# A change to a kernel

A Trainium2 kernel in Tile. Each change is traced through the code before it is run; then its result is given, and at the end why.

## The inputs

From the reference program:

~~~python
D_MODEL = 1024
BATCH = 1
SEQ = 1024
DEPTH = 1
NSA_HEADS = 8
NSA_GROUPS = 2
NSA_HPG = NSA_HEADS // NSA_GROUPS
NSA_DH = 64
CMP_STRIDE = 16
CMP_LEN = 2 * CMP_STRIDE
CMP_HIDDEN = 128
SEL_BLOCK = 64
SEL_TOPK = 16
WINDOW = 512
NSA_QBLOCK = 64
FORCE_BONUS = 1e4
RET_HEADS = 8
RET_DK = 64
RET_DV = 64
RET_CHUNK = 128
ROPE_BASE = 10000.0
D_FF = 2816
EPS = 1e-6
NEG = -1e30
NSA_QW = NSA_HEADS * NSA_DH
NSA_KVW = NSA_GROUPS * NSA_DH
RET_QW = RET_HEADS * RET_DK
RET_VW = RET_HEADS * RET_DV
IN_WIDTHS = [NSA_QW, NSA_KVW, NSA_KVW, NSA_KVW, NSA_KVW, NSA_KVW, NSA_KVW, 3 * NSA_HEADS,
             RET_QW, RET_QW, RET_VW, RET_VW, D_MODEL, D_MODEL]
IN_W = sum(IN_WIDTHS)
kernel_name = "hybrid_nsa_retention_macaron_adaln"
_drawn_inputs = setup_inputs
def setup_inputs(seed: int = 0) -> dict:
    key = jax.random.key(seed)
    ks = jax.random.split(key, 26)
    f32 = jnp.float32
    L, D = DEPTH, D_MODEL
    def nrm(k, shape, s):
        return jax.random.normal(k, shape, f32) * s
    return {
        "x": nrm(ks[0], (BATCH, SEQ, D), 1.0),
        "c": nrm(ks[1], (BATCH, D), 1.0),
        "ada_w": nrm(ks[2], (L, D, 9 * D), D ** -0.5),
        "ada_b": nrm(ks[3], (L, 9 * D), 0.01),
        "norm1_w": 1.0 + nrm(ks[4], (L, D), 0.02),
        "ffn1_w_in": nrm(ks[5], (L, D, 2 * D_FF), D ** -0.5),
        "ffn1_w_out": nrm(ks[6], (L, D_FF, D), D_FF ** -0.5),
        "norm2_w": 1.0 + nrm(ks[7], (L, D), 0.02),
        "w_in": nrm(ks[8], (L, D, IN_W), D ** -0.5),
        "cmp_k_pe": nrm(ks[9], (L, CMP_LEN, NSA_DH), 0.1),
        "cmp_k_w1": nrm(ks[10], (L, CMP_LEN * NSA_DH, CMP_HIDDEN), (CMP_LEN * NSA_DH) ** -0.5),
        "cmp_k_w2": nrm(ks[11], (L, CMP_HIDDEN, NSA_DH), CMP_HIDDEN ** -0.5),
        "cmp_v_pe": nrm(ks[12], (L, CMP_LEN, NSA_DH), 0.1),
        "cmp_v_w1": nrm(ks[13], (L, CMP_LEN * NSA_DH, CMP_HIDDEN), (CMP_LEN * NSA_DH) ** -0.5),
        "cmp_v_w2": nrm(ks[14], (L, CMP_HIDDEN, NSA_DH), CMP_HIDDEN ** -0.5),
        "ret_norm_w": 1.0 + nrm(ks[15], (L, RET_VW), 0.02),
        "w_nsa_up": nrm(ks[16], (L, NSA_QW, D), NSA_QW ** -0.5),
        "w_ret_up": nrm(ks[17], (L, RET_VW, D), RET_VW ** -0.5),
        "w_out": nrm(ks[18], (L, D, D), D ** -0.5),
        "norm3_w": 1.0 + nrm(ks[19], (L, D), 0.02),
        "ffn2_w_in": nrm(ks[20], (L, D, 2 * D_FF), D ** -0.5),
        "ffn2_w_out": nrm(ks[21], (L, D_FF, D), D_FF ** -0.5),
        "final_norm_w": 1.0 + nrm(ks[22], (D,), 0.02),
    }
def setup_inputs(seed=0):
    import zlib
    import numpy as np
    out = dict(_drawn_inputs(seed))
    spreads = {}
    factors = {'ada_b': 4.023,
     'norm1_w': 6.464,
     'norm2_w': 5.112,
     'cmp_k_pe': 75.323,
     'cmp_v_pe': 43.816,
     'ret_norm_w': 25.144,
     'norm3_w': 23.668,
     'final_norm_w': 22.243}
    for name, (base, spread) in spreads.items():
        noise = np.random.default_rng([zlib.crc32(name.encode()), seed]).standard_normal(out[name].shape)
        drawn = base * np.exp(spread * noise) if base else spread * noise
        out[name] = __import__('jax').numpy.asarray(drawn.astype(out[name].dtype))
    for name, factor in factors.items():
        out[name] = (out[name] * factor).astype(out[name].dtype)
    return out
~~~

## The kernel

This version passes the check below. Parts that the changes do not touch are left out, as marked.

~~~python
import itertools
import math
from contextlib import ExitStack
import numpy as np
import concourse.bass as bass
import concourse.tile as tile
from concourse import mybir
F32 = mybir.dt.float32
F32R = mybir.dt.float32r
AF = mybir.ActivationFunctionType
ALU = mybir.AluOpType
AX = mybir.AxisListType
PSUM = bass.MemoryType.PSUM
DRAM = bass.MemoryType.DRAM
P = 128
T = 1024
D = 1024
KD = D // P
NT = T // P
H2 = 512
F = 2816
NF = F // P
EPS = 1e-6
LAG = 500
REG1 = 4
WF = (4, 4)
WM = (3, 3)
LB = 2
RB = 2
FN = "po"
PG = (9, 8, 0)
MN = 0
BW = 6
BP = 5
RI = 1
RG = 2
RK = 2
XC = 5
W0 = 4
KS = 1
W1 = 1
# ... lines 42 to 47 stand in the diff
PREF = ("raw", "u0h", "u0l", "u1h", "u1l")
REG2 = 2
NS = 3
HP = None
TD = 1
PD = 1
SUBP = 1
PN = 0
PB = ((0, 1), (1, 1), (0, 2), (1, 2), (0, 0), (1, 0))
NL = 2
LATE = 3
FILL = ((6, 5, 4), (6, 5, 3, 2, 1, 0), (6, 5, 4, 3, 2, 1), (7, 6, 5, 4, 3))
SL = 300
PL = 1
X1, X2 = 2, 4
NPT = 3
def drain(*gens):
    for g in gens:
        for _ in g:
            pass
def weave(main, fill, n):
    done = 0
    for i, _ in enumerate(main, 1):
        while done < i * n:
            next(fill, None)
            done += 1
def f32(ap):
    return ap.bitcast(F32)
class Layer:
    def __init__(self, ctx, tc, ins, out):
        self.ctx, self.tc, self.nc, self.I, self.out = ctx, tc, tc.nc, ins, out
    def setup(self):
        nc, I = self.nc, self.I
        const = self.ctx.enter_context(self.tc.tile_pool(name="const", bufs=1))
        self.const = const
        self.ident = const.tile([P, P], F32, name="ident")
        nc.sync.dma_start(self.ident, I["k_ident"])
        self.ones = const.tile([P, P], F32, name="ones")
        nc.vector.memset(self.ones, 1.0)
        self.eps = const.tile([P, 1], F32, name="eps")
        nc.vector.memset(self.eps, EPS)
        self.junk = const.tile([P, 1], F32, name="junk")
        self.cols = const.tile([P, 104], F32, name="cols")
        self.silu_c = const.tile([P, KD], F32, name="silu_c")
        self.mod = const.tile([P, 72], F32, name="mod")
        self.ab = const.tile([P, 9, KD], F32, name="ab")
    def columns(self, pool, ps):
        nc, I = self.nc, self.I
        rows = pool.tile([P, P], F32, name="ada_acc", bufs=1)
        nc.scalar.dma_start(rows[80:88, :], I["c"].rearrange("o (j p) -> (o j) p", p=P))
        nc.scalar.dma_start(rows[0:72, :], I["ada_b"].rearrange("o (j p) -> (o j) p", p=P))
        nc.scalar.dma_start(rows[72:80, :], I["norm1_w"].rearrange("o (j p) -> (o j) p", p=P))
        pt = ps.tile([P, H2], F32, name="po")
        nc.tensor.transpose(pt[:, :88], rows[:88, :], self.ident[:88, :88])
        nc.vector.tensor_copy(self.cols[:, :88], pt[:, :88])
        nc.scalar.activation(self.silu_c, self.cols[:, 80:88], AF.Silu)
    def more_columns(self, ps):
        nc = self.nc
        rows = self.tmp.tile([P, P], F32, name="t1", bufs=2)
        for i, n in enumerate(("norm2_w", "norm3_w")):
            nc.sync.dma_start(rows[8 * i:8 * i + 8, :], self.I[n].rearrange("o (j p) -> (o j) p", p=P))
        pt = ps.tile([P, H2], F32, name="po")
        nc.tensor.transpose(pt[:, :16], rows[:16, :], self.ident[:16, :16])
        nc.vector.tensor_copy(self.cols[:, 80:96], pt[:, :16])
    def scale_pair(self, e, pool, ps):
        nc = self.nc
        w = pool.tile([P, KD, 2 * P], F32, name="fw", bufs=4)
        aw = self.I["ada_w"][0].rearrange("(k p) n -> p k n", p=P)
        nc.sync.dma_start(w, aw[:, :, D + 2 * e * P:D + 2 * (e + 1) * P])
        yield
        acc = self.tmp.tile([P, 2 * P], F32, name="t2", bufs=2)
        for k in range(KD):
            s = self.silu_c[:, k:k + 1]
            if k == 0:
                nc.vector.tensor_scalar(acc, w[:, k, :], s, None, op0=ALU.mult)
            else:
                nc.vector.scalar_tensor_tensor(acc, w[:, k, :], s, acc, op0=ALU.mult, op1=ALU.add)
        pm = ps.tile([P, H2], F32, name="pm")
        for i in range(2):
            nc.tensor.matmul(pm[:, i:i + 1], acc[:, i * P:(i + 1) * P], self.ones[:, 0:1], start=True, stop=True)
        m = self.mod[:, 8 + 2 * e:10 + 2 * e]
        nc.vector.tensor_add(m, pm[:, 0:2], self.cols[:, 8 + 2 * e:10 + 2 * e])
        nc.vector.scalar_tensor_tensor(self.ab[:, 1, 2 * e:2 * e + 2], m, 1.0, self.cols[:, 72 + 2 * e:74 + 2 * e],
                                       op0=ALU.add, op1=ALU.mult)
    def shift(self, pool):
        nc = self.nc
        acc = None
        for k in range(0, KD, 2):
            w = pool.tile([P, 2, D], F32, name="fw", bufs=4)
            nc.sync.dma_start(w, self.I["ada_w"][0].rearrange("(k p) n -> p k n", p=P)[:, k:k + 2, 0:D])
# ... lines 138 to 140 left out
            if acc is not None:
                (nc.vector if k == KD - 2 else nc.gpsimd).tensor_add(a, a, acc)
            acc = a
        return acc
    def ada(self, j, pool, ps):
        nc = self.nc
        acc = pool.tile([P, D], F32, name="ada_acc", bufs=1)
        for k in range(KD):
            w = self.W.tile([P, D], F32, name="raw", bufs=self.wr)
            nc.sync.dma_start(w, self.I["ada_w"][0, k * P:(k + 1) * P, j * D:(j + 1) * D])
            s = self.silu_c[:, k:k + 1]
            if k == 0:
                nc.vector.tensor_scalar(acc, w, s, None, op0=ALU.mult)
            else:
                nc.vector.scalar_tensor_tensor(acc, w, s, acc, op0=ALU.mult, op1=ALU.add)
        m = pool.tile([P, KD], F32, name="ada_m", bufs=2)
        for g in range(2):
            pm = ps.tile([P, 4, P], F32, name="po")
            for i in range(4):
                nc.tensor.transpose(pm[:, i, :], acc[:, (4 * g + i) * P:(4 * g + i + 1) * P], self.ident)
            nc.vector.tensor_reduce(m[:, 4 * g:4 * g + 4], pm, axis=AX.X, op=ALU.add)
        self.ada_end(j, m)
    def ada_end(self, j, pm):
# ... lines 164 to 167 left out
        if kind == 1:
            nc.vector.scalar_tensor_tensor(self.ab[:, j, :], m, 1.0, self.cols[:, 72 + 8 * i:80 + 8 * i],
                                           op0=ALU.add, op1=ALU.mult)
        elif kind == 2:
            nc.vector.tensor_scalar(self.ab[:, j, :], m, 1.0 if i == 1 else 0.5, None, op0=ALU.mult)
    def load_x(self, pool, ps, hf, state, xb, junk):
# ... lines 174 to 177 left out
        for t in range(4 * hf, 4 * hf + 4):
            x = xb[:, t - 4 * hf, :]
            nc.sync.dma_start(x, self.I["x"][0, t * P:(t + 1) * P, :])
# ... lines 181 to 190 left out
    def squares(self, d, hf, pool, state):
        nc = self.nc
        h = self.hT[d][:, hf * H2:(hf + 1) * H2]
        if hf not in state:
# ... lines 195 to 227 left out
    def norm_u(self, i, hf, u, d, bc, shift=True, pool_lo=2):
        nc = self.nc
        s = slice(hf * H2, (hf + 1) * H2)
        a = self.ab[:, 3 * i + 1, d:d + 1]
        uh, ul = u[hf][0][:, d, :], u[hf][1][:, d, :]
        t = self.tmp.tile([P, H2], F32, name="tn", bufs=2)
        nc.vector.scalar_tensor_tensor(t, self.hT[d][:, s], a, bc, op0=ALU.mult, op1=ALU.mult)
# ... lines 235 to 258 left out
    def weights(self, src, shape):
        raw = self.W.tile(shape, F32, name="raw", bufs=self.wr)
        i = self.nc.sync.dma_start(raw, src)
# ... lines 262 to 273 left out
    def combine(self, u, pool, us, first):
        nc = self.nc
        T2, T3, T4 = [tuple(pool.tile([P, 4, H2], F32R, name="t%d%s" % (i, x)) for x in "hl") for i in (2, 3, 4)]
# ... lines 277 to 300 left out
    def wset(self, src, ca, cb, pool):
        nc = self.nc
        raw = []
        for c in (ca, cb):
            raw.append(self.W.tile([P, KD, P], F32, name="raw", bufs=self.wr))
            nc.sync.dma_start(raw[-1], src[:, :, c:c + P])
# ... lines 307 to 314 left out
        a1, a2 = put(a)
# ... lines 316 to 322 left out
        s1, s2 = put(s)
        s3, s4 = put(r)
        b2, = put(b[:, 4:8])
        return a1, a2, s4, b2, s1, s2, s3
    def wset_n(self, src, ca, cb, pool):
        nc = self.nc
        n = 2 * P
        def load(r, c):
            t = self.W.tile([P, 4, n], F32, name="raw", bufs=self.wr)
            nc.sync.dma_start(t, src[:, 4 * r:4 * r + 4, c:c + n])
# ... lines 333 to 339 left out
        b1, b2, a1, a2 = load(0, cb), load(1, cb), load(0, ca), load(1, ca)
        s1, s2 = [pool.tile([P, 4, n], F32, name="S", bufs=2) for _ in range(2)]
        ws = {1: put(a1), 2: put(a2)}
        nc.gpsimd.tensor_add(s1, b1, b2)
        nc.gpsimd.tensor_sub(s2, s1, a1)
        ws[6] = put(s2)
        nc.gpsimd.tensor_sub(b1, a1, b1)
        ws[7] = put(b1)
        ws[4] = put(b2)
        ws[5] = put(s1)
        nc.gpsimd.tensor_sub(s2, a2, s2)
# ... lines 351 to 388 left out
    def set_t(self, src, ca, cb, us, pool, sink):
        ws = self.wset(src, ca, cb, pool)
# ... lines 391 to 395 left out
    def set_n(self, src, ca, cb, us, pool, sink):
        ws = self.wset_n(src, ca, cb, pool)
# ... lines 398 to 411 left out
    def hidden(self, src, f, us, pool):
        nc = self.nc
        last = []
        def sink(n, hf, t):
# ... lines 416 to 425 left out
            nc.sync.dma_start(self.d_g[f, :, hf * H2:(hf + 1) * H2], g)
        drain(self.set_t(src, f * P, F + f * P, us, pool, sink))
    def ffn(self, i, w_in, w_out, u, state, reg, first=None, norms=(), then=iter(()), side=()):
# ... lines 429 to 433 left out
        def gated(pp, hf, f, bias=None):
# ... lines 435 to 441 left out
            nc.sync.dma_start(self.d_g[f, :, hf * H2:(hf + 1) * H2], sa)
# ... lines 443 to 456 left out
        def seven():
            for d in range(KD):
                nc.sync.dma_start(self.d_h[d], self.hT[d])
            self.c_h.close()
            pool = self.pool(c_s, "seven%d" % i, "right")
            us = []
            comb = self.combine(u, pool, us, pool)
            next(comb)
            return pool, us, comb
        fs = range(2)
        if first is not None:
            next(first)
            ws = []
            for f in fs:
                ws.append(load(f))
                next(first)
            pps = [self.psA.tile([P, 2, H2], F32, name="s") for f in fs]
            pps = [[pp[:, x, :] for x in range(2)] for pp in pps]
            blocks(first, pps, ws)
            next(first)
            p1 = [self.psO.tile([P, H2], F32, name="po") for x in range(2)]
            for p, w in zip(p1, ws[0]):
                self.mm_u(p, w, u, 1)
            bhl = next(first)
            hp = self.tc.high_priority()
            hp.__enter__()
            pb = self.psO.tile([P, 4, P], F32, name="po")
            for x, w in enumerate(ws[0] + ws[1]):
                for q in range(2):
                    for k in range(KD):
                        nc.tensor.matmul(pb[0:2, x, :], bhl[:, k, :], w[q][:, k, :],
                                         start=q == 0 and k == 0, stop=q == 1 and k == KD - 1)
            rows = self.tmp.tile([P, 4, P], F32, name="t1", bufs=2)
            nc.scalar.copy(rows[0:2], pb[0:2])
            for x in range(4):
                nc.tensor.transpose(pb[:, x, 0:2], rows[0:2, x, :], self.ident[:2, :2])
            bias = self.normp.tile([P, 4], F32, name="bias")
            nc.vector.tensor_reduce(bias, pb[:, :, 0:2], axis=AX.X, op=ALU.add)
            hp.__exit__(None, None, None)
            p2 = [self.psO.tile([P, H2], F32, name="po")]
            self.mm_u(p2[0], ws[1][0], u, 1)
            for x, (f, pp) in enumerate(zip(fs, pps)):
                gated(pp, 0, f, bias[:, 2 * x:2 * x + 2])
            gated(p1, 1, 0, bias[:, 0:2])
            p2.append(self.psO.tile([P, H2], F32, name="po"))
            self.mm_u(p2[1], ws[1][1], u, 1)
            gated(p2, 1, 1, bias[:, 2:4])
            drain(first)
            pool, us, comb = seven()
        else:
            self.sub = nc.gpsimd
            ws = [load(f) for f in fs]
            self.sub = nc.vector
            pps = [[self.psO.tile([P, H2], F32, name="po") for x in range(2)] for f in fs]
            blocks(norms[0], pps, ws)
            drain(*norms)
            pool, us, comb = seven()
            for pp, f in zip(pps, fs):
                gated(pp, 0, f)
            for wab, f in zip(ws, fs):
                plain(wab, 1, f)
        for f in range(2, reg):
            wab = load(f)
            for hf in range(2):
                plain(wab, hf, f)
        drain(comb)
        for f in range(reg, NF):
            self.hidden(wi, f, us, pool)
            if side and (f - reg) % 2 == SD:
                side.pop(0)()
        c_s.close()
        self.open_h("hT_%d" % i)
        c_a = ExitStack()
        pool = self.pool(c_a, "acc%d" % i, "right")
        acc = {q: pool.tile([P, 4, H2], F32, name="acc%d" % q) for q in (1, 6, 7, 5)}
        acc = {q: [a[:, d, :] for d in range(4)] for q, a in acc.items()}
        slots = []
        for x in SLOTS:
            if x == "raw":
                t = self.W.tile([P, 2, H2], F32, name=x, bufs=self.wr)
# ... lines 537 to 545 stand in the diff
            prs.append([(o + k, o + m + k) for k in range(m)])
            o += 2 * m
        chunks = prs
        have = have or {}
        todo = []
        for c, prs in enumerate(chunks):
            groups = [("a1", "b11"), ("a2", "b21"), ("b1", "b2", "s1", "b12"), ("b22",)]
            if c == len(chunks) - 1:
                groups.append(groups.pop(1))
            for names in groups:
# ... lines 556 to 576 stand in the diff
                    nc.sync.dma_start(self.hT[d][:, hf * H2:(hf + 1) * H2], self.d_h[d, :, hf * H2:(hf + 1) * H2])
                    continue
                if key in have:
                    continue
                take(key)
                if src is not None:
                    nc.sync.dma_start(have[key][1], src)
        def take(key):
            x = 0
            if key[0] == len(chunks) - 1:
                late = key[2] in ("a2", "b22")
                x = min(range(len(free)), key=lambda x: (free[x][0].startswith("u0") == late, x))
            have[key] = free.pop(x)
        unit, done = [0], []
        def ops(c, k, q):
            g = lambda n: have[c, k, n][1]
            drop = lambda n: free.append(have.pop((c, k, n)))
            ren = lambda a, b: have.__setitem__((c, k, b), have.pop((c, k, a)))
            pool = nc.gpsimd
            if q == 5:
                pool.tensor_add(g("s1"), g("b1"), g("b2"))
                pool.tensor_sub(g("b11"), g("b12"), g("b11"))
                ren("b11", "t1")
            elif q == 7:
                pool.tensor_sub(g("b1"), g("a1"), g("b1"))
                ren("b1", "s3")
                pool.tensor_sub(g("b12"), g("b22"), g("b12"))
                ren("b12", "t3")
            elif q == 6:
                pool.tensor_sub(g("s1"), g("s1"), g("a1"))
                ren("s1", "s2")
                pool.tensor_sub(g("t1"), g("b22"), g("t1"))
                ren("t1", "t2")
                drop("a1")
            n = {1: ("a1", "b11"), 2: ("a2", "b21"), 3: ("s4", "b22"), 4: ("b2", "t4"), 5: ("s1", "t1"),
                 6: ("s2", "t2"), 7: ("s3", "t3")}[q]
            w = self.W.tile([P, 2, 2, H2], F32R, name="wp", bufs=self.wb)
            u = unit[0]
            unit[0] += 1
            res = []
            for x in range(2):
                nc.scalar.copy(w[:, x, 0], g(n[x]))
                eng = pool if u % SPN == SPN - 1 and x == 0 else nc.vector
                eng.tensor_sub(w[:, x, 1], g(n[x]), f32(w[:, x, 0]))
                res.append((w[:, x, 0], w[:, x, 1]))
            done.append((c, k, q))
            if q in (2, 6) and (c, k, 8 - q) in done:
                pool.tensor_sub(g("b21"), g("b21"), g("t2"))
                ren("b21", "t4")
                pool.tensor_sub(g("a2"), g("a2"), g("s2"))
                ren("a2", "s4")
                drop("s2")
                drop("t2")
            if q in (3, 4, 7):
                for x in n:
                    drop(x)
            return res
        def res(r, hf, d, x, end=False):
            self.residual(i, 4 * r + d, hf, x)
            if end:
                self.squares(4 * r + d, hf, self.normp, state)
        def post(q, d, p, c, last):
            A = {x: acc[x][d] for x in acc}
            if q in (2, 3, 4):
                res(q == 4, q == 3, d, p, last)
                return
            if q == 6 and last:
                res(1, 0, d, p)
                nc.scalar.copy(A[1], p)
                return
            if c == 0:
                nc.scalar.copy(A[q], p)
            else:
                nc.vector.tensor_add(A[q], A[q], p)
            if not last:
                return
# ... lines 653 to 657 left out
            elif q == 7:
# ... lines 659 to 662 left out
        def second(d):
            A = {x: acc[x][d] for x in acc}
# ... lines 665 to 669 left out
        for c, prs in enumerate(chunks):
            last = c == len(chunks) - 1
            m = len(prs)
            for j, q in enumerate((1, 5, 7, 6, 2, 4, 3) if last else (1, 2, 5, 7, 6, 4, 3)):
                if (len(chunks) - 1 - c + j) % 2 == 0:
# ... lines 675 to 682 left out
                if q == 3 and last and m <= self.wb:
                    xs = [ops(c, k, q) for k in range(m)]
                    for d in range(4):
# ... lines 686 to 688 left out
                        next(then, None)
                        next(then, None)
# ... lines 691 to 701 left out
                if last and q == 4:
                    next(then, None)
                    for d in range(4, KD):
                        self.squares(d, 1, self.normp, state)
                elif last and q == 6:
                    for d in range(4):
                        second(d)
    def residual(self, i, d, hf, po):
        h = self.hT[d][:, hf * H2:(hf + 1) * H2]
        self.nc.vector.scalar_tensor_tensor(h, po, self.ab[:, 3 * i + 2, d:d + 1], h, op0=ALU.mult, op1=ALU.add)
# ... lines 712 to 744 left out
    def compress(self, keep, pool):
# ... lines 746 to 750 left out
        for b, n in enumerate("kv"):
            kst = pool.tile([P, 2, T], F32, name="kst", bufs=1)
            src = self.d_c[b].rearrange("(g d) t -> d g t", g=2)
            nc.sync.dma_start(kst[0:64], src)
            nc.sync.dma_start(kst[64:128, :, 0:T - 1], src[:, :, 1:T])
            w1 = pool.tile([P, 16, P], F32, name="w1", bufs=2)
            nc.sync.dma_start(w1, self.I["cmp_%s_w1" % n][0].rearrange("(o p) n -> p o n", p=P))
            w2 = pool.tile([P, 64], F32, name="w2", bufs=2)
            nc.sync.dma_start(w2, self.I["cmp_%s_w2" % n][0])
            pe = pool.tile([16, P], F32, name="pe", bufs=1)
            nc.sync.dma_start(pe, self.I["cmp_%s_pe" % n][0].rearrange("(o s) d -> o (s d)", s=2))
# ... lines 762 to 765 left out
            acc = pool.tile([P, P], F32, name="pea", bufs=1)
            nc.vector.tensor_scalar(acc, w1[:, 0, :], peT[:, 0:1], None, op0=ALU.mult)
            for o in range(1, 16):
                nc.vector.scalar_tensor_tensor(acc, w1[:, o, :], peT[:, o:o + 1], acc, op0=ALU.mult, op1=ALU.add)
            pb = self.psR.tile([P, H2], F32, name="pt")
            nc.tensor.matmul(pb[:, 0:1], acc, self.ones[:, 0:1], start=True, stop=True)
# ... lines 772 to 801 left out
    def ret_core(self, r, pool):
        nc, I = self.nc, self.I
        rc = {}
        for n, shape, src in (("dec", [P, 2, 2, P], I["k_dec"][:, 2 * r:2 * r + 2]), ("qdec", [P, 2, P], I["k_qdec"][:, 2 * r:2 * r + 2]),
                              ("kdec", [P, 4], I["k_kdec"][:, 4 * r:4 * r + 4]), ("cdec", [P, 2], I["k_cdec"][:, 2 * r:2 * r + 2])):
            rc[n] = pool.tile(shape, F32, name="rc_" + n)
            nc.sync.dma_start(rc[n], src)
        state = pool.tile([P, 2, 64], F32, name="state", bufs=2)
        xs = []
        for c in range(NT):
# ... lines 812 to 816 left out
            nc.sync.dma_start(cs, I["k_cs"][c])
# ... lines 818 to 854 left out
                new = pool.tile([P, 2, 64], F32, name="state", bufs=2)
# ... lines 856 to 910 left out
        for hf in range(2):
# ... lines 912 to 918 left out
    def keys(self, pool):
# ... lines 920 to 922 left out
        for b in range(2):
            src = self.d_k[b].rearrange("(g d) t -> d g t", g=2)
            for hf in range(2):
                s = slice(hf * H2, (hf + 1) * H2)
                a = self.stage()
                for r in range(2):
                    nc.sync.dma_start(a[64 * r:64 * r + 64], src[:, :, s])
# ... lines 930 to 935 left out
    def values(self, pool, stage):
        nc = self.nc
        self.V2 = []
        for x, n in enumerate("hl"):
# ... lines 940 to 947 left out
    def queries(self, p, pool, stage):
        nc = self.nc
        src = self.d_q[p].rearrange("(j d) t -> d j t", j=2)
        Q = self.Q[p] = pool.tile([P, 2, T], F32R, name="t3" + "hl"[p % 2])
        lr = slice(64, 128) if p < 2 else slice(0, 64)
        for hf in (1, 0):
            s = slice(hf * H2, (hf + 1) * H2)
            a = stage()
            for r in range(2):
                nc.sync.dma_start(a[64 * r:64 * r + 64], src[:, :, s])
            nc.scalar.copy(Q[:, :, s], a)
            nc.vector.tensor_sub(Q[lr, :, s], a[lr], f32(Q[lr, :, s]))
    def scores(self, ps, h, b, i, k0, kn, off):
# ... lines 961 to 965 left out
        while a < off + kn:
# ... lines 967 to 972 left out
    def attention(self, pool, sp, stage, psS, psT, psO, fill):
        nc = self.nc
        room = [self.big.tile([P, 4, T], F32, name="u0" + x) for x in "hl"]
        room = [t[:, k, :] for t in room for k in range(4)]
        mk = {}
        for n, w in (("mw", 6 * P), ("mc", H2)):
            mk[n] = sp.tile([P, w], F32, name="S", bufs=2)
            nc.sync.dma_start(mk[n], self.I["k_" + n])
        for p in range(4):
            g = p // 2
            for i in range(NT - 1, -1, -1):
                if p and p < 3 and i == 7:
                    self.queries(p + 1, sp, stage)
                elif i in FILL[p]:
# ... lines 987 to 1065 left out
                        nc.gpsimd.tensor_copy(hi, pf[:, :n])
                        nc.gpsimd.tensor_sub(lo, pf[:, :n], f32(hi))
                    else:
                        nc.scalar.copy(hi, pt[:, :n])
                        nc.vector.tensor_sub(lo, pt[:, :n], f32(hi))
                    for bi, ((b, kt), o, _) in enumerate(grp):
                        first = gi == 0 and bi == 0
                        last = gi == len(groups) - 1 and bi == len(grp) - 1
                        for m, x in enumerate((hi, lo)):
                            if b == 2:
                                for j in range(2):
                                    nc.tensor.matmul(ot[:, j * P:(j + 1) * P], self.v2c[:, j, g, :], x[:, o:o + P],
                                                     start=False, stop=False)
                            else:
                                nc.tensor.matmul(ot, self.V2[kt // 4][:, kt % 4, b, g, :], x[:, o:o + 2 * P],
                                                 start=first and m == 0, stop=last and m == 1)
                if i % 4 == 3:
                    o32 = self.tmp.tile([P, H2], F32, name="t1", bufs=2)
                th = self.tmp.tile([64, 2 * P], F32, name="t2", bufs=2)
                nc.scalar.copy(th, ot[64:128, :])
                for j in range(2):
                    nc.vector.tensor_add(o32[64 * j:64 * j + 64, (i % 4) * P:(i % 4 + 1) * P],
                                         ot[0:64, j * P:(j + 1) * P], th[:, j * P:(j + 1) * P])
                if i % 4 == 0:
                    e = slice(i * P, (i + 4) * P)
                    if p < 3:
                        nc.sync.dma_start(self.d_on[p, :, e], o32)
                        continue
                    if i:
                        drain(fill)
                        onsa = [self.big.tile([P, 4, T], F32R, name="u0" + x) for x in "hl"]
                    nc.scalar.copy(onsa[0][:, p, e], o32)
                    nc.vector.tensor_sub(onsa[1][:, p, e], o32, f32(onsa[0][:, p, e]))
        return onsa
    def load_split(self, src, o, k, a):
        nc = self.nc
        nc.sync.dma_start(a, src)
        nc.scalar.copy(o[0][:, k, :], a)
        nc.gpsimd.tensor_sub(o[1][:, k, :], a, f32(o[0][:, k, :]))
    def ret_up(self, sp, stage, ps):
        nc = self.nc
        o = [self.big.tile([P, 4, T], F32R, name="u1" + x) for x in "hl"]
        for k in range(4):
            self.load_split(self.d_ret[k], o, k, stage().rearrange("p a b -> p (a b)"))
            yield
        wr = self.I["w_ret_up"][0].rearrange("(k p) n -> p k n", p=P)
        for d0 in range(0, KD, 2):
            w = sp.tile([P, 2, 2, 4, P], F32R, name="t4l")
            for x in range(2):
                raw = self.tmp.tile([P, 4, P], F32, name="tn", bufs=2)
                nc.sync.dma_start(raw, wr[:, :, (d0 + x) * P:(d0 + x + 1) * P])
                nc.scalar.copy(w[:, x, 0], raw)
                nc.gpsimd.tensor_sub(w[:, x, 1], raw, f32(w[:, x, 0]))
            for x in range(2):
                for hf in range(2):
                    s = slice(hf * H2, (hf + 1) * H2)
                    po = ps.tile([P, H2], F32, name=FN)
                    with self.tc.high_priority(-LAG):
                        self.mm3(po, [((w[:, x, 0, k, :], w[:, x, 1, k, :]), (o[0][:, k, s], o[1][:, k, s])) for k in range(4)])
                    a = self.tmp.tile([P, H2], F32, name="tg", bufs=2)
                    nc.sync.dma_start(a, self.d_gab[KD + d0 + x, :, s])
                    nc.vector.tensor_mul(a, a, po)
                    nc.sync.dma_start(self.d_gab[KD + d0 + x, :, s], a)
                    yield
    def merge(self, onsa, mix, pool):
        nc = self.nc
        wn = self.I["w_nsa_up"][0].rearrange("(k p) n -> p k n", p=P)
        for d in range(KD):
            w = self.weights(wn[:, :, d * P:(d + 1) * P], [P, 4, P])
            for hf in range(2):
                s = slice(hf * H2, (hf + 1) * H2)
                a = self.tmp.tile([P, H2], F32, name="tn", bufs=2)
                nc.sync.dma_start(a, self.d_gab[d, :, s])
                b = pool.tile([P, H2], F32, name="ga", bufs=2)
                nc.sync.dma_start(b, self.d_gab[KD + d, :, s])
                po = self.psO.tile([P, H2], F32, name="po")
# ... lines 1142 to 1155 stand in the diff
        nc.sync.dma_start(w, self.I["final_norm_w"].partition_broadcast(P))
        for hf in range(2):
            r = self.rstd_cols(hf, pool, self.psA.tile([P, 2, H2], F32, name="s")[:, 0, :], state)
            for j in range(4):
                t = 4 * hf + j
                o = pool.tile([P, D], F32, name="raw", bufs=self.wr)
                for g in range(2):
                    p = ps.tile([P, 4, P], F32, name="po")
                    for i in range(4):
                        nc.tensor.transpose(p[:, i, :], self.hT[4 * g + i][:, t * P:(t + 1) * P], self.ident)
                    e = slice(g * H2, (g + 1) * H2)
                    nc.vector.scalar_tensor_tensor(o[:, e], p.rearrange("p a b -> p (a b)"), r[:, j:j + 1], w[:, e],
                                                   op0=ALU.mult, op1=ALU.mult)
                nc.sync.dma_start(self.out[0, t * P:(t + 1) * P, :], o)
    def run(self, stage=9):
        tc = self.tc
        self.setup()
        state = {}
        nc = self.nc
        self.w_in = self.I["w_in"][0].rearrange("(k p) n -> p k n", p=P)
        def pool(ctx, name, side="left"):
            return ctx.enter_context(tc.tile_pool(name=name, bufs=1, side=side, reuse_waits="tile"))
        def psum(ctx, name, bufs):
            return ctx.enter_context(tc.tile_pool(name=name, bufs=bufs, space=PSUM, reuse_waits="tile"))
        self.pool = pool
        ctx = self.ctx
        dram = ctx.enter_context(tc.tile_pool(name="spill", bufs=1, space=DRAM))
        self.d_h = dram.tile([KD, P, T], F32, name="d_h")
        self.d_gab = dram.tile([2 * KD, P, T], F32, name="d_gab")
        self.d_ret = dram.tile([4, P, T], F32, name="d_ret")
        self.d_on = dram.tile([3, P, T], F32, name="d_on")
        self.d_c = dram.tile([2, P, T], F32, name="d_c")
        self.d_k = dram.tile([2, P, T], F32, name="d_k")
        self.d_q = dram.tile([4, P, T], F32, name="d_q")
        self.d_va = dram.tile([NT, P, 256], F32, name="d_va")
        self.d_rn = dram.tile([2, 2, NT, P, 512], F32, name="d_rn")
        self.d_g = dram.tile([NF, P, T], F32, name="d_g")
        self.sub = nc.vector
        self.after = None
        self.lag = 0
        self.hp = HP
        self.tmp = pool(ctx, "tmp")
        big = self.big = pool(ctx, "big")
        def half(hf):
            return tuple(big.tile([P, KD, H2], F32R, name="u%d%s" % (hf, x)) for x in "hl")
        self.half = half
        c_ps = ExitStack()
        def open_psum():
            self.psA = psum(c_ps, "psA", 2)
            self.psO = psum(c_ps, "psO", 4)
        self.psA = psum(c_ps, "psA", 2)
        self.open_W("W1", *WF)
        u = []
        c_f, c_m = ExitStack(), ExitStack()
        self.normp = pool(c_m, "norm1", "right")
        def open_h(name):
            self.c_h = ExitStack()
            self.hAll = pool(self.c_h, name, "right").tile([P, KD, T], F32, name="hT")
            self.hT = [self.hAll[:, d, :] for d in range(KD)]
        self.open_h = open_h
        open_h("hT")
        work = pool(c_f, "ada", "right")
        def first():
            c1 = ExitStack()
            ps = psum(c1, "ps0", 1)
            po = psum(c1, "ps1", 2)
            self.columns(self.normp, po)
            self.sub = nc.gpsimd
            pairs = [self.scale_pair(e, work, ps) for e in range(4)]
            xb = [big.tile([P, 4, D], F32, name="u1%s" % x) for x in "hl"]
            x0 = self.load_x(self.normp, po, 0, state, xb[0], self.hAll[:, 0:2, H2:])
            x1 = self.load_x(self.normp, po, 1, state, xb[1],
                             xb[0][:, 0, :].rearrange("p (a b) -> p a b", a=2))
            next(x0)
            next(pairs[0])
# ... lines 1231 to 1259 left out
            acc = self.shift(work)
            bhl = self.normp.tile([P, KD, 2], F32R, name="bhl")
            with tc.high_priority():
                pm = self.psO.tile([P, H2], F32, name="po")
                for i in range(KD):
                    nc.tensor.matmul(pm[:, i:i + 1], acc[:, i * P:(i + 1) * P], self.ones[:, 0:1], start=True, stop=True)
# ... lines 1266 to 1275 left out
        u1 = []
        then = self.norm(1, 0, u1, self.normp, state)
        self.ffn(0, self.I["ffn1_w_in"], self.I["ffn1_w_out"], u, state, REG1, first(),
                 then=then if stage != 1 else iter(()), side=side)
# ... lines 1280 to 1287 left out
        def open_mixer():
            for d in range(KD):
                nc.sync.dma_start(self.d_h[d], self.hT[d])
# ... lines 1291 to 1294 left out
            nc.sync.dma_start(self.valid, self.I["k_valid"])
            return
            yield
        u = u1
        norm = self.norm(1, 1, u1, self.normp, state)
# ... lines 1300 to 1302 left out
        gen = self.first_proj(u, (then, second()))
        next(gen)
        c_t = ExitStack()
        sp = pool(c_n, "sevenm", "right")
        us = []
        comb = self.combine(u, sp, us, pool(c_t, "sevenf", "right"))
        next(comb)
        drain(gen)
        for b in range(2):
            self.plain_t(512 + b * P, u, self.d_c[b])
        drain(comb)
        c_t.close()
        c_ps.close()
        self.psO = psum(c_ps, "psM", 3)
        self.psR = psum(c_ps, "psR", 1)
        def to(dst):
            def sink(n, hf, t):
                nc.sync.dma_start(dst[n][:, hf * H2:(hf + 1) * H2], t)
            return sink
        def to_gate(d):
            def sink(n, hf, t):
                nc.scalar.activation(t, t, AF.Sigmoid)
                nc.sync.dma_start(self.d_gab[d + (KD if n == "b" else 0), :, hf * H2:(hf + 1) * H2], t)
            return sink
        def to_ret(r, kind):
            if kind == 0:
                w = sp.tile([P, 256], F32, name="rw", bufs=1)
                nc.sync.dma_start(w, self.I["ret_norm_w"][0, 256 * r:256 * r + 256].partition_broadcast(P))
            def sink(n, t0, t):
                if kind == 0 and n == "b":
                    nc.scalar.activation(t, t, AF.Silu)
                    nc.gpsimd.tensor_mul(t, t, w[:, None, :].to_broadcast([P, 2, 256]))
                o = 256 if n == "b" else 0
                nc.sync.dma_start(self.d_rn[r, kind, t0:t0 + 2, :, o:o + 256].rearrange("t p c -> p t c"), t)
            return sink
        def sets_ret(r):
            c = 256 * r
            yield from self.set_n(self.w_in, 2328 + c, 2840 + c, us, sp, to_ret(r, 0))
            yield from self.set_n(self.w_in, 1304 + c, 1816 + c, us, sp, to_ret(r, 1))
        def sets():
            yield from self.set_t(self.w_in, 768, 1024, us, sp, to({"a": self.d_k[0], "b": self.d_k[1]}))
            for p in (0, 2):
                yield from self.set_t(self.w_in, p * P, (p + 1) * P, us, sp, to({"a": self.d_q[p], "b": self.d_q[p + 1]}))
            for d in range(KD):
                if d == KD - KS:
                    yield "late"
                yield from self.set_t(self.w_in, 3352 + d * P, 4376 + d * P, us, sp, to_gate(d))
        drain(sets_ret(0))
        more = sets_ret(1)
        fill = itertools.chain(more, sets())
        for r in range(2):
            with ExitStack() as c1:
                weave(self.ret_core(r, pool(c1, "ret", "right")), fill, W1)
            drain(more)
        with ExitStack() as c1:
            weave(self.compress(self.keep, pool(c1, "cmp", "right")), fill, W0)
        kv = pool(c_n, "kv", "right")
        for x in fill:
            if x == "late":
                break
        weave(self.keys(kv), fill, 2)
        drain(fill)
        c_ps.close()
        c_a = ExitStack()
        psT, psS, psO = psum(c_a, "psT", NPT), psum(c_a, "psS", NS), psum(c_a, "psOT", 1)
        psF = psum(c_a, "psF", 1) if FN == "po" else psT if FN == "pt" else psS
        self.Q = {}
        self.queries(0, sp, self.stage)
        self.values(sp, self.stage)
        self.c_w.close()
        def stage():
            return sp.tile([P, 2, H2], F32, name="t4h")
        att = pool(c_a, "att")
        self.queries(1, sp, stage)
        onsa = self.attention(att, sp, stage, psS, psT, psO, self.ret_up(sp, stage, psF))
        c_a.close()
# ... lines 1379 to 1384 stand in the diff
        mp = pool(c_x, "mix", "right")
        mix = [mp.tile([P, KD, H2], F32, name="mix%d" % hf) for hf in range(2)]
        with ExitStack() as c1:
            self.merge(onsa, mix, pool(c1, "gab", "right"))
# ... lines 1389 to 1395 stand in the diff
                c.close()
            return
        norms = (then, self.norm(2, 1, u, self.normp, dict(state)))
        state = {}
        c_x.close()
        self.ffn(2, self.I["ffn2_w_in"], self.I["ffn2_w_out"], u, state, REG2, norms=norms)
        self.finish(self.W, self.psO, state)
        for c in (self.c_h, c_m, self.c_w, c_ps):
            c.close()
_INS = ["x", "c", "ada_w", "ada_b", "norm1_w", "ffn1_w_in", "ffn1_w_out", "norm2_w", "w_in",
        "cmp_k_pe", "cmp_k_w1", "cmp_k_w2", "cmp_v_pe", "cmp_v_w1", "cmp_v_w2", "ret_norm_w",
        "w_nsa_up", "w_ret_up", "w_out", "norm3_w", "ffn2_w_in", "ffn2_w_out", "final_norm_w"]
def constants():
    f = np.float32
    p = np.arange(P)
    pos = np.arange(T, dtype=f)
    inv = f(10000.0) ** (-np.arange(32, dtype=f) / f(32))
    ang = pos[:, None] * inv[None, :]
    cos, sin = np.cos(ang).astype(f), np.sin(ang).astype(f)
    tok = lambda a: np.ascontiguousarray(a.reshape(NT, P, -1).transpose(1, 0, 2))
    lg = np.log(1.0 - 2.0 ** (-5.0 - np.arange(8, dtype=np.float64)))
    dec = np.where(p[None, :] >= p[:, None], np.exp(-lg[:, None, None] * (p[:, None] + 1.0)), 0.0) / 8
    head = lambda pr: 2 * pr + (p // 64)
    qdec = np.stack([np.exp(lg[head(j)][:, None] * (p[None, :] + 1.0)) for j in range(4)], 1)
    kdec = np.exp(lg[None, :] * (127.0 - p[:, None])) / 8
    cdec = np.stack([np.exp(lg[head(j)] * 128.0) for j in range(4)], 1)
    neg = f(-1e30)
    tri = np.where(p[None, :] <= p[:, None], f(0), neg)
    far = np.where(p[None, :] > p[:, None], f(0), neg)
    z = np.zeros((P, P), f)
    n = np.arange(64)
    t = np.arange(T)
    mc = np.where((16 * n[None, :] + 31 <= t[:, None]) & (n[None, :] < 63), f(0), neg)
    return {
        "k_ident": np.eye(P, dtype=f),
        "k_cs": np.stack([cos, cos, -sin, sin], 1).reshape(NT, P, 2, 64),
        "k_dec": np.ascontiguousarray(dec.reshape(2, 2, 2, P, P).transpose(3, 0, 2, 1, 4)).reshape(P, 4, 2, P).astype(f), "k_qdec": qdec.astype(f),
        "k_kdec": kdec.astype(f), "k_cdec": cdec.astype(f),
        "k_mw": np.concatenate([far, z, z, z, z, tri], 1).astype(f),
        "k_mc": tok(mc.astype(f)).reshape(P, H2), "k_valid": (p >= 31).astype(f)[:, None],
    }
def kernel(**inputs):
    import concourse.bacc as bacc
    from concourse.bass_utils import run_bass_kernel_spmd
    nc = bacc.Bacc("TRN2", target_bir_lowering=False, num_devices=1)
    arrays = {n: np.ascontiguousarray(inputs[n]) for n in _INS}
    arrays.update(constants())
    args = {n: nc.dram_tensor(n, a.shape, mybir.dt.from_np(a.dtype), kind="ExternalInput").ap()
            for n, a in arrays.items()}
    out = nc.dram_tensor("out_0_dram", (1, T, D), F32, kind="ExternalOutput").ap()
    with tile.TileContext(nc, schedule_with_timeline_sim=True) as tc, ExitStack() as ctx:
        Layer(ctx, tc, args, out).run()
    r = run_bass_kernel_spmd(nc, [arrays], core_ids=[0])
    return r.results[0]["out_0_dram"]
~~~

## The check

Each version is built for the chip and then run in the instruction-level simulator with its race detector on. The run must end, and the outputs must be finite and agree with the reference within bounds. A version can fail by a data race, a semaphore race, a deadlock, NaN or inf, wrong values, a read of memory that it has not written, or a refusal by the build. The simulator fills memory that was never written with NaN and refuses most reads of bytes that still belong to an earlier tile. Tile gives a tile its slot at its first write; tiles of one tag take their slots in the order in which the code first writes them, while other ready work may be reordered; a deadlock over slots is found when the kernel is built.

## Change 1, to the kernel above

~~~diff
--- before.py
+++ after.py
@@ -42,6 +42,7 @@
 SD = 1
 CH = (4, 3, 4)
 SPN = 4
+H1 = "a2"
 HQ = (6, 4)
 SQ = 4
 SLOTS = ("u0h", "u0l", "raw", "raw", "raw", "raw", "u1h", "u1l")
@@ -537,9 +538,9 @@
             else:
                 t = self.big.tile([P, KD, H2], F32, name=x)
             slots += [(x, t[:, k, :]) for k in range(2 if x == "raw" else KD)]
-        self.out_seven(i, CH, lambda f: w_out[0, f * P:(f + 1) * P, :], lambda f: self.d_g[f], slots, acc, True, state, then)
+        self.out_seven(i, CH, lambda f: w_out[0, f * P:(f + 1) * P, :], lambda f: self.d_g[f], slots, acc, state, then)
         c_a.close()
-    def out_seven(self, i, chunks, wsrc, gsrc, free, acc, load_h, state, then, have=None):
+    def out_seven(self, i, chunks, wsrc, gsrc, free, acc, state, then, have=None):
         nc = self.nc
         o, prs = 0, []
         for m in chunks:
@@ -556,21 +557,18 @@
                 for k, (f1, f2) in enumerate(prs):
                     for n in names:
                         f = f2 if n in ("a2", "b2", "b21", "b22") else f1
-                        if n == "s1":
+                        if n == "s1" or (c, k, n) in have:
                             src = None
-                        elif len(n) == 2:
-                            e = 0 if n[0] == "a" else 1
-                            src = wsrc(f)[:, e * H2:(e + 1) * H2]
                         else:
-                            e = int(n[2]) - 1
-                            src = gsrc(f)[:, e * H2:(e + 1) * H2] if (c, k, n) not in have else None
+                            e = int(n[2]) - 1 if len(n) == 3 else n[0] == "b"
+                            src = (gsrc if len(n) == 3 else wsrc)(f)[:, e * H2:(e + 1) * H2]
                         todo.append(((c, k, n), src))
-                if load_h and c == 0 and names[0] == "a2":
+                if c == 0 and names[0] == (H1 if len(chunks) > 1 else "a1"):
                     todo += [("h", (d, 0)) for d in range(4)]
-            if load_h and c == 0:
+            if c == 0:
                 todo += [("h", (d, 0)) for d in range(4, 8)] + [("h", (d, 1)) for d in range(8)]
         def fetch():
-            while todo and free:
+            while todo and (free or todo[0][0] == "h" or todo[0][0] in have):
                 key, src = todo.pop(0)
                 if key == "h":
                     d, hf = src
@@ -1142,14 +1140,24 @@
                 self.mm3(po, [((w[0][:, k, :], w[1][:, k, :]), (onsa[0][:, k, s], onsa[1][:, k, s])) for k in range(4)])
                 nc.vector.tensor_mul(a, a, po)
                 nc.gpsimd.tensor_add(mix[hf][:, d, :], a, b)
-            self.tc.keep_in_program_order(nc.sync.dma_start(self.hT[d], self.d_h[d]))
-    def project_out(self, mix, state, then):
-        places = [self.big.tile([P, KD, H2], F32, name=n) for n in ("u1h", "u1l", "u0h", "u0l")]
+    def load_out(self):
+        have = {}
+        places = [self.big.tile([P, KD, H2], F32, name="u1" + x) for x in "hl"]
+        for e in range(2):
+            for f in range(KD):
+                w = places[e][:, f, :]
+                self.nc.sync.dma_start(w, self.I["w_out"][0, f * P:(f + 1) * P, e * H2:(e + 1) * H2])
+                have[0, f % 4, "ab"[e] + "12"[f // 4]] = ("u1", w)
+        return have
+    def project_out(self, mix, have, state, then):
+        places = [self.big.tile([P, KD, H2], F32, name="u0" + x) for x in "hl"]
         places = [[t[:, k, :] for k in range(KD)] for t in places]
-        free = [("u1", t) for p in places[:2] for t in p] + [("u0", t) for t in places[2][:4]]
-        acc = {5: places[2][4:], 1: places[3][:4], 7: places[3][4:]}
-        have = {(0, k % 4, "b%d%d" % (k // 4 + 1, hf + 1)): ("mix", mix[hf][:, k, :]) for k in range(KD) for hf in range(2)}
-        self.out_seven(1, (4,), lambda f: self.I["w_out"][0, f * P:(f + 1) * P, :], None, free, acc, False, state, then, have)
+        free = [("u0", t) for t in places[0][:4]]
+        acc = {5: places[0][4:], 1: places[1][:4], 7: places[1][4:]}
+        for k in range(KD):
+            for hf in range(2):
+                have[0, k % 4, "b%d%d" % (k // 4 + 1, hf + 1)] = ("mix", mix[hf][:, k, :])
+        self.out_seven(1, (4,), None, None, free, acc, state, then, have)
     def finish(self, pool, ps, state):
         nc = self.nc
         w = pool.tile([P, D], F32, name="raw", bufs=self.wr)
@@ -1379,6 +1387,7 @@
         c_n.close()
         self.open_W("W3", *WF)
         open_psum()
+        have = self.load_out()
         c_x, c_m = ExitStack(), ExitStack()
         self.normp = pool(c_m, "norm2", "right")
         open_h("hT2")
@@ -1389,7 +1398,7 @@
         state = {}
         u = []
         then = self.norm(2, 0, u, self.normp, state) if stage != 2 else iter(())
-        self.project_out(mix, state, then)
+        self.project_out(mix, have, state, then)
         if stage == 2:
             self.finish(self.W, self.psO, state)
             for c in (c_x, self.c_h, c_m, self.c_w, c_ps):
~~~

### Trace

1. The diff, in order.
 - New constant `H1 = "a2"`.
 - `ffn` calls `out_seven` without the `load_h` argument, and the signature loses it.
 - The todo builder merges the two source branches. Any key already in `have` gets `src = None`.
 - The `h` loads (`d_h` to `hT`) are queued for every caller, after the group headed by `a2` for several chunks or `a1` for one.
 - `fetch` continues with `free` empty when the head is `h` or is already in `have`.
 - `merge` loses its eight `hT[d]` loads, which were kept in program order.
 - New `load_out` makes 16 DMAs of `w_out` into tiles `u1h`, `u1l`, [128, 8, 512] F32.
 - `project_out` allocates only `u0h`, `u0l` and passes four free slots, three accumulators and the prefilled `have`.
 - `run` calls `load_out` after `open_psum()` and hands `have` on.

2. `H1` and the ffn callers. `CH = (4, 3, 4)` has three chunks, so `names[0] == (H1 if len(chunks) > 1 else "a1")` tests "a2" at c = 0, as before. `have` is empty while todo is built, so every source but that of s1 is a slice. For "b1", `n[0] == "b"` is True, so the slice is 512:1024. For "a1" it is 0:512. For "b21", e = 0 and gsrc is used with f2. Each equals the old source.

3. Does the relaxed `fetch` move the h loads in ffn to a dangerous place? Slots: u0h 8, u0l 8, four raw tiles 8, u1h 8, u1l 8, so 40. Chunk 0 with m = 4 takes a1, b11, a2, b21, b1, b2, s1, b12, b22, so 36. Four slots are free when the last h items are reached, so the old condition also let them through in the first call. Chunk 1 then begins with `a1` on the remaining four slots. Could a todo key be in `have` by accident through a rename? `ren` makes t1, s3, t3, s2, t2, t4, s4, none of which is ever a todo name. The ffn path is unchanged in effect.

4. `load_out` keys against the pairing. `prs.append([(o + k, o + m + k) for k in range(m)])` with m = 4, o = 0 gives pairs (0,4), (1,5), (2,6), (3,7).
 - f = 0, e = 0: key (0, 0, "a1"), rows 0:128, columns 0:512. Old source for a1: f1 = 0, e = 0. Equal.
 - f = 5, e = 0: key (0, 1, "a2"), rows 640:768. Old: f2 = 5. Equal.
 - f = 3, e = 1: key (0, 3, "b1"), rows 384:512, columns 512:1024. Old: f1 = 3, e = 1. Equal.
 - f = 7, e = 1: key (0, 3, "b2"). Old: f2 = 7. Equal.
 Sixteen distinct keys, sixteen distinct slices of the two tiles. The mix keys have three characters and the same formula as before, so no key is overwritten.

5. `wsrc` and `gsrc` are now None. Is either called? With one chunk the groups become (a1, b11), (b1, b2, s1, b12), (b22), (a2, b21). All names but s1 are in `have`, and s1 takes the `n == "s1"` arm. Neither None is called.

6. `fetch` in the projection. Todo: a1, b11 in `have`; h (0..3, 0); b1, b2 in `have`; s1 four times; b12, b22, a2, b21 in `have`; h (4..7, 0) and (0..7, 1). The first call skips the first eight, issues four h loads and skips eight more. Four s1 keys take the four u0h slots, and `free` is then 0. Does the loop stop before the remaining h loads? b12 satisfies `todo[0][0] in have`, as do b22, a2, b21, and the h items satisfy `todo[0][0] == "h"`. All 16 halves of hT are loaded, 4 + 4 + 8, covering d 0..7 and both hf. The lines that call `fetch` are left out, but a1 formerly entered `have` only through it, so a call precedes the first `ops`.

7. hT reads. The printed `residual` reads `h` after those writes in code order. hT2 now gets its memory at this later first write. Between `merge` and `project_out` the printed lines create `then` as a generator without advancing it, so nothing there reads hT. Losing `keep_in_program_order` removes a scheduling order. The dependency from the `d_h` stores to these loads is through a DRAM tile that Tile tracks, and it makes the semaphore wait. The Trainium skill says a DMA reading what another wrote needs the first one's completion semaphore; that tracked edge supplies it.

8. u1 slots. Who held `u1h`/`u1l` before `load_out`? `ret_up`'s `o`, read by its mm3 matmuls at lowered priority. `drain(fill)` in `attention` puts all of those before `load_out` in the code, so the new tiles' first DMA waits for their release. Those matmuls need loads, PSUM slots and `tg` stores all written earlier, and none needs the new tiles. No cycle. `merge` in between uses `raw`, `wp`, `tn`, `ga`, `po`, the mix tiles and onsa under u0, so it asks for no u1 slot.

9. u0 slots. onsa holds u0h and u0l until merge's last matmul. The new u0 tiles are first written by `scalar.copy(A[q], p)` at q = 1 and by the s1 add at q = 5, both after merge. s1 is written by `pool.tensor_add(g("s1"), g("b1"), g("b2"))` before any read. acc 5 uses u0h 4..7, s1 uses 0..3, acc 1 and 7 use u0l: disjoint.

10. Does `then` ask for u0 while the old tile is still to be read? Order is 1, 5, 7, 6, 2, 4, 3. s1 becomes s2 at q = 6, and after q = 2 `drop("s2")` ends it. q = 4 reads b2 (u1) and t4 (mix). q = 3 reads s4, the renamed a2 in u1, and b22 in mix. The accumulators end with `second(d)` at q = 6. The printed `next(then, None)` calls come at the end of q = 4 and within q = 3, after the last u0 use. Previously a1 sat in u0 until q = 6, and now s1 stays until q = 2, still before q = 4. This closes for the printed calls.

11. In-place updates. At q = 7 b1 = a1 - b1 overwrites u1l after q = 5 read b1 for s1. At q = 6 s1 - a1 reads a1 before it is dropped. At q = 2 a2 - s2 follows the q = 2 copies of a2. Tile tracks WAR on these slices. Dropped entries go to `free`, but todo is empty, so none is reused. GpSimd touches only SBUF here.

12. Space: u1 tiles are 8·512·4 = 16384 bytes, the size the tag already has. No new tag or pool appears, and PSUM is untouched.

13. Weighing. The riskiest new access is the early `w_out` load into u1, closed by `drain(fill)` and the slot release of step 8. Next is the fetch with `free` empty, closed by the new loop condition in step 6. The u0 lifetime of s1 closes with `drop("s2")` before the first printed `next(then)`. No fault was met, so the forecast is that the version passes, with some doubt left to the unprinted lines.

Verdict before the run: it passes the check (chance of passing: 90 in 100).

### Result

The version passed the check.

## Why change 1 passed

A near version read memory that it had not written, or went out of bounds:

~~~text
RuntimeError: Attempt to read data for sbuf tensor hT_14712 (id: 1664) accessed memory that's potentially conflicting with
  - t3l_12531 (line 949, 
~~~

From that version to this one:

~~~diff
--- before.py
+++ after.py
@@ -43,5 +43,5 @@
 CH = (4, 3, 4)
 SPN = 4
-H1 = "b1"
+H1 = "a2"
 HQ = (6, 4)
 SQ = 4
@@ -564,10 +564,10 @@
                             src = (gsrc if len(n) == 3 else wsrc)(f)[:, e * H2:(e + 1) * H2]
                         todo.append(((c, k, n), src))
-                if c == 0 and names[0] == H1:
+                if c == 0 and names[0] == (H1 if len(chunks) > 1 else "a1"):
                     todo += [("h", (d, 0)) for d in range(4)]
             if c == 0:
                 todo += [("h", (d, 0)) for d in range(4, 8)] + [("h", (d, 1)) for d in range(8)]
         def fetch():
-            while todo and free:
+            while todo and (free or todo[0][0] == "h" or todo[0][0] in have):
                 key, src = todo.pop(0)
                 if key == "h":
~~~

The easiest place to break is the projection, where `hT` is loaded only through `fetch`. Its single chunk has four free slots, and the other data keys are already in `have`. The queue order is a1 and b11 keys, four h loads, then for each k b1, b2, s1, b12. The fourth s1 empties `free` with one b12, the b22, a2 and b21 keys, and twelve h loads still queued. None of these needs a slot, and `while todo and (free or todo[0][0] == "h" or todo[0][0] in have)` lets them all through.

The near version had `while todo and free`, and H1 = "b1" put even the first four h loads behind the s1 keys. Its first fetch therefore stopped with all 16 queued until a `drop` refilled `free`. The message reports a read of `hT_14712` over bytes of `t3l_12531`, a tile that `queries` takes from the "sevenm" pool. That fits the `hT2` projection. The reader is likely the `h` operand of `residual`, traced before its load; the message does not name it.

The deciding rule comes from the code and the check: `hT` must be written before its first read. The early `w_out` loads are kept right by `drain(fill)`, which places the last uses of the old u1 tiles before them, and by Tile's slot wait.

The trace in hindsight. The forecast was right. Step 6 decided it, by finding that the h loads pass with `free` at 0. Step 6 is false in its order: "issues four h loads and skips eight more". The builder loops over k outside the names, so only b1 and b2 of k = 0, two keys, are skipped before the first s1, and a single b12 follows the fourth. The coverage of 16 loads stands. Steps 6, 7 and 10 rest partly on the left-out calls of `fetch` and `next`. The pass settles in the simulator that `hT` is written before its reads and that the u0 and u1 lifetimes hold. It settles nothing about the chip.

To carry over. When loads that need no slot share a queue with keys that do, run the queue by hand to the point where the free list is empty, and check that every load still behind it is issued before its first reader.
